# A change to a kernel

A Trainium2 kernel in raw Bass. Each change is traced through the code before it is run; then its result is given, and at the end why.

## The inputs

From the reference program:

~~~python
D_MODEL = 1024
BATCH = 1
SEQ = 1024
DEPTH = 1
DEC_BATCH = 1
DEC_SEQ = 32
PAST_LEN = 2048
CHUNK = 64
N_META = 16
Q_BLOCK = 128
EPS = 1e-6
NEG = -1e30
MLA_HEADS = 8
QK_NOPE = 64
QK_ROPE = 32
V_DIM = 64
Q_LORA = 256
KV_LORA = 128
ROPE_BASE = 10000.0
ATTN_SCALE = (QK_NOPE + QK_ROPE) ** -0.5
MLA_DIM = MLA_HEADS * V_DIM
MLA_COLS = Q_LORA + KV_LORA + QK_ROPE
RWKV_HEADS = 8
RWKV_HEAD = 64
RWKV_DIM = RWKV_HEADS * RWKV_HEAD
DECAY_LORA = 64
AAA_LORA = 64
GATE_LORA = 128
LNX_EPS = 64e-5
RWKV_COLS = 3 * RWKV_DIM + DECAY_LORA + AAA_LORA + GATE_LORA
IN_COLS = MLA_COLS + RWKV_COLS
MIX_DIM = MLA_DIM + RWKV_DIM
D_FF = -(-8 * D_MODEL // (3 * 256)) * 256
kernel_name = 'hymba_mla_rwkv7_streaming_step'
~~~

The reference program's inputs, by name, type and shape:

~~~text
x_prompt: float32 [1, 1024, 1024]
x_sample: float32 [1, 32, 1024]
cache_kv_latent: float32 [1, 2048, 128]
cache_k_rope: float32 [1, 2048, 32]
state_wkv: float32 [1, 8, 64, 64]
state_shift: float32 [1, 1792]
meta_tokens: float32 [16, 1024]
norm_mix_g: float32 [1024]
w_in: float32 [1024, 2208]
q_norm_g: float32 [256]
w_q_up: float32 [256, 768]
kv_norm_g: float32 [128]
w_kv_up: float32 [128, 1024]
qn_nope_g: float32 [64]
qn_rope_g: float32 [32]
kn_nope_g: float32 [64]
kn_rope_g: float32 [32]
attn_out_g: float32 [512]
mu_shift: float32 [1792]
w0: float32 [512]
w2: float32 [64, 512]
a0: float32 [512]
a2: float32 [64, 512]
g2: float32 [128, 512]
k_k: float32 [512]
k_a: float32 [512]
r_k: float32 [8, 64]
lnx_g: float32 [512]
lnx_b: float32 [512]
w_out: float32 [1024, 1024]
norm_ffn_g: float32 [1024]
w_gate: float32 [1024, 2816]
w_up: float32 [1024, 2816]
w_down: float32 [2816, 1024]
~~~

## The kernel

This version passes the check below. Parts that the changes do not touch are left out, as marked.

~~~python
import numpy as np
from contextlib import ExitStack
import concourse.bass as bass
from concourse import mybir
F32 = mybir.dt.float32
ALU = mybir.AluOpType
ACT = mybir.ActivationFunctionType
AX = mybir.AxisListType
P = 128
D = 1024
KD = D // P
SEQ, META, SAMPLE, PAST = 1024, 16, 32, 2048
CHUNK = 64
TILES = SEQ // P + 1
SAMPLE_ROW = CHUNK
H = 8
NOPE, ROPE, VD = 64, 32, 64
QKD = NOPE + ROPE
QL, KVL = 256, 128
MLA = QL + KVL + ROPE
RW = 512
LORA = 64
GATE = 128
RCOLS = 3 * RW + 2 * LORA + GATE
# ... lines 25 to 28 left out
TOK = SEQ + SAMPLE
# ... lines 30 to 89 left out
def bcast(ap, axis, n):
    shape = list(ap.shape)
    shape.insert(axis, n)
    return ap.unsqueeze(axis).broadcast_to(shape)
def layer_inputs(nc, g, io, phase):
    sb, sem = phase.sb, g.sem
    pb, psum = g.pb, g.psum
# ... lines 97 to 102 left out
    mixed = [sb(f"mixed{i}", [P, RCOLS]) for i in range(2)]
    wq = sb("wq", [P, QL // P, H * QKD])
    wkv = sb("wkv", [P, H * (NOPE + VD)])
    k_new = sb("k_new", [QKD, H, SAMPLE])
    q_new = sb("q_new", [QKD, H, SAMPLE])
# ... lines 108 to 116 left out
    krn = sb("krn", [P, 3, ROPE])
    kr = sb("kr", [P, ROPE])
    st24 = sb("st24", [P, 24])
    n8 = sb("n8", [P, 8])
# ... lines 121 to 127 stand in the diff
    k96 = area[:, 0:768].rearrange("p (h d) -> p h d", h=H)
    q96 = area[:, 768:1536].rearrange("p (h d) -> p h d", h=H)
    sqk = area[:, 1536:2048].rearrange("p (h d) -> p h d", h=H)
    sqq = area[:, 2048:2816].rearrange("p (h d) -> p h d", h=H)
    rope2 = area[:, 1536:2048].rearrange("p (a h d) -> p a h d", a=2, h=H)
    qts = area[0:QKD, 1536:2560].rearrange("p (h n) -> p h n", h=H)
    kts = area[0:QKD, 2816:3840].rearrange("p (h n) -> p h n", h=H)
# ... lines 135 to 162 left out
    yb = sb("yb", [P, RW])
    ysq = sb("ysq", [P, RW])
    bv = sb("bv", [P, RW])
    rwT = sb("rwT", [P, 4, P])
    SP_ = sb("state_p", [P, 4, CHUNK])
    SS_ = sb("state_s", [P, 4, CHUNK])
# ... lines 169 to 172 left out
    CT, HQ, LAST = PAST // P, H * SAMPLE, TILES - 1
# ... lines 174 to 178 left out
    wT, krT, sqa, sqb, qr, ones = split(flat(wsl[1]), H * P, CT // 4 * P, RW, RW, HQ, P)
# ... lines 180 to 182 left out
    cT, krc, r8, wT = (x.rearrange("p (t n) -> p t n", n=n) for x, n in ((cT, P), (krc, ROPE), (r8, 8), (wT, P)))
# ... lines 184 to 192 left out
    def v_(name):
        a, w = VEC[name]
        return vec[:, a:a + w]
# ... lines 196 to 200 left out
    heads = lambda ap: ap.rearrange("p (h n) -> p h n", h=H)
    eye8 = bcast(c_("eye"), 1, H)
    half = ROPE // 2
# ... lines 204 to 210 stand in the diff
        st_lat st_kv st_rw st_end init_ok w_sl0 w_sl1 w_sl2 dve_run act_run pool_run dve_once act_once pool_once
        cache_in cnew_in wT_ps wT_ok qn_ps qa_ok qr_ok krT_ps krT_ok kn_ps sq_ok red_ok ms_ok r_ok s_ps
        s1_ok sc_ok ct_ps ct_ok new_ok fill mx_ok end_ps top_ok diag_ok sub_ok e_ok inv_ok pcn_ok pct_ok
        asq_ok am_ok ar_ok as_ok at_ok""".split()
    s = {n: sem(n) for n in names}
    def tab(t):
        a = CON["rope"][0] + t * 2 * ROPE
        return con[:, a:a + 2 * ROPE]
# ... lines 219 to 229 left out
    def _(sp):
# ... lines 231 to 233 left out
        for n in range(SLOTS):
            sp.dma_start(wsl[n][:, :, :], io.w_in[n]).then_inc(s[f"w_sl{n}"], 16)
# ... lines 236 to 242 stand in the diff
            sp.dma_start(io.rwT[:, :, t * P:(t + 1) * P], rwT[:, :, :]).then_inc(s["st_rw"], 16)
        def shift(f):
            b = f % 2
            pr, sh = proj[b][:, MLA:], mixed[b]
            sp.wait_ge(s["p_ok"], f * IPC + IPC)
            if f == 0:
                sp.wait_ge(s["init_ok"], 1)
                sp.dma_start(proj[b][P - 1:P, MLA:], proj[b][META - 1:META, MLA:]).then_inc(s["sh_in"], 16)
                for a in (0, CHUNK):
                    sp.dma_start(sh[a + 16:a + CHUNK, :], pr[a + 15:a + CHUNK - 1, :]).then_inc(s["sh_in"], 16)
                    sp.dma_start(sh[a + 1:a + 16, :], pr[a:a + 15, :]).then_inc(s["sh_in"], 16)
                sp.dma_start(sh[CHUNK:CHUNK + 1, :], io.state_shift).then_inc(s["sh_in"], 16)
                sp.dma_start(io.shift_s, pr[SAMPLE_ROW + SAMPLE - 1:SAMPLE_ROW + SAMPLE, :]).then_inc(s["sh_in"], 16)
                return
            if f >= 2:
                sp.wait_ge(s["Y_ps"], f - 1)
                sp.wait_ge(s["bonv_ok"], f - 1)
# ... lines 260 to 272 left out
        def step(t):
# ... lines 274 to 283 left out
            if f < TILES:
                sp.wait_ge(s["kr_ok"], f + 1)
                if f == 0:
                    sp.dma_start(io.c_p[0:META, :], lat[0:META, QL:]).then_inc(s["st_lat"], 16)
                    sp.dma_start(io.kr_p[0:META, :], kr[0:META, :]).then_inc(s["st_lat"], 16)
                    sp.dma_start(io.c_s, lat[SAMPLE_ROW:SAMPLE_ROW + SAMPLE, QL:]).then_inc(s["st_lat"], 16)
                    sp.dma_start(io.kr_s, kr[SAMPLE_ROW:SAMPLE_ROW + SAMPLE, :]).then_inc(s["st_lat"], 16)
                else:
                    a = f * P + META - P
                    sp.dma_start(io.c_p[a:a + P, :], lat[:, QL:]).then_inc(s["st_lat"], 16)
                    sp.dma_start(io.kr_p[a:a + P, :], kr[:, :]).then_inc(s["st_lat"], 16)
                sp.wait_ge(s["v_ok"], f + 1)
                sp.wait_ge(s["kts_ok"], f + 1)
                if f == 0:
                    sp.dma_start(v_rows[0:META], vst[0:META]).then_inc(s["st_kv"], 16)
                    sp.dma_start(io.kT[:, :, 0:META], kts[:, :, 0:META]).then_inc(s["st_kv"], 16)
                    sp.wait_ge(s["qts_ok"], 1)
                else:
# ... lines 302 to 304 left out
                    sp.wait_ge(s["qts_ok"], f + 1)
                    sp.dma_start(io.qT[:, :, (f - 1) * P:f * P], qts).then_inc(s["st_kv"], 16)
        for t in range(-1, TILES):
            step(t)
        sp.dma_start(io.shift_p, proj[LAST % 2][P - 1:P, MLA:]).then_inc(s["st_end"], 16)
# ... lines 310 to 320 left out
    def _(pe):
# ... lines 322 to 325 left out
        class Fill:
            def __init__(self, p):
                self.p, self.u, self.means = p, 0, 0
            def __call__(self, n):
# ... lines 330 to 335 left out
                for u in range(self.u, self.u + n):
                    piece, part = u // 4, u % 4
# ... lines 338 to 351 left out
        def ssq(p, fill):
            if p >= TILES:
                return
            if fill.u % 4 == 0 and p >= 2:
                pe.wait_ge(s["p_ok"], fill.p * IPC + fill.u // 4)
            fill.means = p + 1
            pe.wait_ge(s["xs_ok"], p + 1)
            if p:
                pe.wait_ge(s["mean_ok"], p)
            mm(pb[0][:, 400:401], xs[:, :], c_("one")).then_inc(s["ssq_ps"], 1)
        def transposes_lat(f):
            if f >= TILES:
                return
            pe.wait_ge(s["lat_ok"], f + 1)
            if f:
                pe.wait_ge(s["GKm_ok"], f)
            for j in range(3):
                last = pe.transpose(pb[4][:, j * P:(j + 1) * P], lat[:, j * P:(j + 1) * P], ident)
            last.then_inc(s["latT_ps"], 1)
        def transposes_rw(t):
            pe.wait_ge(s["rw_ok"], t + 1)
# ... lines 373 to 392 left out
        def up(f):
# ... lines 394 to 400 left out
            pe.wait_ge(s["z_ok"], f + 1)
            pe.wait_ge(s["az_ok"], f + 1)
# ... lines 403 to 405 left out
            last.then_inc(s["up_ps"], 1)
        def transposes_k(f):
# ... lines 408 to 413 stand in the diff
            last.then_inc(s["kT_ps"], 1)
        def transposes_q(f):
            if f >= TILES:
                return
            pe.wait_ge(s["q96_ok"], f + 1)
            for h in range(H):
                last = pe.transpose(pb[6 + h // 4][0:QKD, h % 4 * P:(h % 4 + 1) * P], q96[:, h, :], ident)
            last.then_inc(s["qT_ps"], 1)
        def cum(f):
            if f >= TILES:
                return
            pe.wait_ge(s["sig_ok"], f + 1)
            pe.wait_ge(s["kts_ok"], f + 1)
            mm(pb[4][:, :], c_("cum_inc"), sig[:, :])
            pe.wait_ge(s["qts_ok"], f + 1)
# ... lines 429 to 472 left out
        def level_t(t, i):
            pe.wait_ge(s["Ls_ok"], t * n_lv + i + 1)
            pe.wait_ge(s["E_ok"], t * (n_lv + 1) + i + 1)
            if i == 0 and t:
                pe.wait_ge(s["yc_ok"], t)
            for h in range(H):
                w = slice(h // 2 * 64, h // 2 * 64 + 64)
                for c in range(2):
                    last = mm(pb[1 + h % 2][own(h, c), w], Ls[i % 2][chunk(c), h, :], Em[chunk(c), h, :])
            last.then_inc(s["T1_ps"], 1)
        def level_ed(t, i):
# ... lines 484 to 490 stand in the diff
                    q = own(h, c)
                    last = mm(pb[1 + h % 2][chunk(c), w], Dm[q, h, :], T1h[q, h, :])
# ... lines 493 to 495 left out
        def values(t):
            V = heads(mixed[t % 2][:, 2 * RW:3 * RW])
# ... lines 498 to 556 left out
        def gate(t):
            pe.wait_ge(s["S_ok"], 2 * t + 2)
            mm(pb[3][:, :], loraT[t % 2][:, P:2 * P], g2[:, :]).then_inc(s["gate_ps"], 1)
# ... lines 560 to 586 left out
        def sample_keys(t, k):
# ... lines 588 to 598 left out
            mm(A[:, :], cT[:, k, :], wkv[:, :].rearrange("p (h n) -> p h n", h=H)[:, :, 0:NOPE]).then_inc(s["kn_ps"], 1)
            if k < 2:
                pe.wait_ge(s["D_ok"], LAST * n_lv + 1)
# ... lines 602 to 606 left out
            if k % 4 == 3:
# ... lines 608 to 610 left out
                else:
                    pe.wait_ge(s["rwT_ok"], LAST)
# ... lines 613 to 615 left out
        def sample_top():
            pe.wait_ge(s["ct_ok"], CT // 4)
            pe.wait_ge(s["mx_ok"], CT + 1)
            for f in range(2):
                last = pe.transpose(bank_c[:, f * P:(f + 1) * P], mx[:, f * P:(f + 1) * P], ident)
            last.then_inc(s["end_ps"], 1)
            pe.wait_ge(s["diag_ok"], 2)
            for f in range(2):
                last = mm(banks_b[0][:, f * P:(f + 1) * P], ones, diag[:, f, :])
            last.then_inc(s["end_ps"], 1)
# ... lines 626 to 634 left out
        def sample_heads():
# ... lines 636 to 640 left out
            for h in range(H):
                last = mm(banks_b[0][0:SAMPLE, h * VD:(h + 1) * VD], pcT[:, h * SAMPLE:(h + 1) * SAMPLE],
                          wkv[:, h * P + NOPE:(h + 1) * P])
# ... lines 644 to 646 left out
                last = pe.transpose(banks_b[1][:, j * SAMPLE:(j + 1) * SAMPLE], at_s[:, j * P:(j + 1) * P], ident[0:SAMPLE, 0:SAMPLE])
            last.then_inc(s["end_ps"], 1)
        pe.wait_ge(s["con_in"], 32)
# ... lines 650 to 656 stand in the diff
        transposes_lat(0)
        F(4)
        transposes_lora(0)
        F(2)
        lora(0)
        F(2)
        up(0)
        F(4)
        F(2)
        transposes_k(0)
        F(2)
        transposes_q(0)
        ssq(2, F)
        F(2)
        cum(0)
        F(2)
        transposes_x(0)
        F(2)
        scores_b(0)
        F.rest()
        scores_k(0)
        for t in range(TILES):
            f = t + 1
            F = Fill(t + 2)
            level_t(t, 0)
            F(2)
            sample_setup(t, 0)
# ... lines 684 to 694 stand in the diff
            level_ed(t, 1)
            F(1)
            transposes_lora(f)
            sample_keys(t, 3)
            level_t(t, 2)
            lora(f)
            F(1)
# ... lines 702 to 706 left out
            level_t(t, 3)
            F(2)
            sample_keys(t, 6)
            level_ed(t, 3)
            F(1)
            sample_keys(t, 7)
            level_t(t, 4)
            F(1)
# ... lines 715 to 718 left out
            F(2)
            sample_keys(t, 9)
            absorb(t)
            transposes_k(f)
            F(1)
            sample_keys(t, 10)
# ... lines 725 to 738 stand in the diff
            sample_keys(t, 14)
            outputs(t)
            gate(t)
            F(1)
            sample_keys(t, 15)
            scores_b(f)
            F(2)
            scores_k(f)
            F.rest()
        sample_top()
        sample_mix()
        transposes_rw(LAST)
        sample_heads()
    @block.scalar
    def _(act):
        run = Run(act, "act_run")
        copy = lambda out, in_, **k: act.activation(out, in_, ACT.Copy, **k)
        four = lambda bank: bank.rearrange("p (h n) -> p h n", h=4)
        def piece(p, n):
            if p >= TILES:
                return
            at = p * IPC + n
            if n == 0:
                act.wait_ge(s["rstd_ok"], p + 1)
                if p >= 1:
                    act.wait_ge(s["sh_in"], shifted(p - 1))
                if p >= 2:
                    act.wait_ge(s["xr_ok"], p - 1)
                    act.wait_ge(s["xv_ok"], p - 1)
            act.wait_ge(s["ip_ps"], at + 1)
            copy(proj[p % 2][:, n * IPW:(n + 1) * IPW], pb[0][:, 0:IPW], scale=rstd[p % 2][:, 0:1]).then_inc(s["p_ok"], 1)
            if at + SLOTS < TILES * IPC:
                act.dma_start(wsl[at % SLOTS][:, :, :], io.w_in[(at + SLOTS) % IPC]).then_inc(s[f"w_sl{at % SLOTS}"], 16)
        def squares_lat(f):
# ... lines 773 to 780 left out
            act.activation(junk[:, 0:ROPE], pr[:, QL + KVL:MLA], ACT.Square, accum_out=st3[:, 2:3]).then_inc(s["lat_ssq"], 1)
        def latents(f):
            if f >= TILES:
                return
            act.wait_ge(s["latT_ps"], f + 1)
            copy(latT, pb[4][:, 0:QL + KVL]).then_inc(s["latT_ok"], 1)
        def rw_out(t):
# ... lines 788 to 790 left out
            copy(rwT[:, :, :], pb[5 if t < LAST else 3][:, :].rearrange("p (j n) -> p j n", j=4)).then_inc(s["rwT_ok"], 1)
        def lora_in(f):
# ... lines 793 to 797 left out
            copy(lw[:, LORA:P], xm[:, 3 * RW + LORA:3 * RW + P]).then_inc(s["lw_ok"], 1)
            act.activation(sg, xm[:, 3 * RW + P:], ACT.Tanh, scale=0.5).then_inc(s["sg_e"], 1)
        def lora_out(f):
# ... lines 801 to 803 left out
            copy(loraT[f % 2][:, :], pb[6][:, 0:2 * P]).then_inc(s["loraT_ok"], 1)
        def sigmoids(f):
            if f >= TILES:
                return
            act.wait_ge(s["z_ok"], f + 1)
            act.activation(sig[:, :], sig[:, :], ACT.Tanh, scale=0.5).then_inc(s["z_e"], 1)
            act.wait_ge(s["az_ok"], f + 1)
            act.activation(av[:, :], av[:, :], ACT.Tanh, scale=0.5).then_inc(s["a_e"], 1)
# ... lines 812 to 816 left out
        def growth(f):
            if f >= TILES:
                return
            act.wait_ge(s["sig_ok"], f + 1)
            act.activation(aA[f % 2][:, :], sig[:, :], ACT.Exp, scale=DECAY).then_inc(s["eA_ok"], 1)
        def up_out(f):
            if f >= TILES:
                return
            act.wait_ge(s["up_ps"], f + 1)
            kv = [four(pb[4 + i][:, :]) for i in range(2)]
            qp = [four(pb[6 + i][:, 0:384]) for i in range(2)]
            run(act.activation(sqk[:, 0:4, :], kv[0][:, :, 0:NOPE], ACT.Square))
            act.activation(sqk[:, 4:8, :], kv[1][:, :, 0:NOPE], ACT.Square).then_inc(s["sqk_ok"], 1)
            run(act.activation(sqq[:, 0:4, :], qp[0], ACT.Square))
# ... lines 831 to 836 stand in the diff
            act.wait_ge(s["kT_ps"], f + 1)
            run(copy(kts[:, 0:4, :], four(pb[4][0:QKD, :])))
            copy(kts[:, 4:8, :], four(pb[5][0:QKD, :])).then_inc(s["kts_ok"], 1)
        def queries_out(f):
# ... lines 841 to 848 stand in the diff
                copy(k_new[:, :, :], kts[:, :, SAMPLE_ROW:SAMPLE_ROW + SAMPLE]).then_inc(s["act_once"], 1)
                last = copy(q_new[:, :, :], qts[:, :, SAMPLE_ROW:SAMPLE_ROW + SAMPLE])
            last.then_inc(s["qts_ok"], 1)
        def decays(f):
# ... lines 853 to 855 left out
            act.activation(kK[f % 2][:, :], pb[4][:, :], ACT.Exp, scale=-1.0).then_inc(s["kK_e"], 1)
            act.activation(rR[:, :], pb[4][:, :], ACT.Exp).then_inc(s["rR_e"], 1)
            act.activation(pc[f % 2][:, :], pb[6][:, 0:8], ACT.Exp).then_inc(s["pc_ok"], 1)
        def x_out(f):
# ... lines 860 to 862 left out
            run(copy(XT[:, 0], pb[4][:, :].rearrange("p (a n) -> p a n", a=4)))
            copy(XT[:, 1], pb[5][:, :].rearrange("p (a n) -> p a n", a=4)).then_inc(s["XT_act"], 1)
        def l_out(f):
# ... lines 866 to 868 left out
            run(copy(Lraw[:, 0::2, :], four(pb[6][:, 0:256])))
            copy(Lraw[:, 1::2, :], four(pb[7][:, 0:256])).then_inc(s["Lraw_ok"], 1)
        def e_out(t, i):
            act.wait_ge(s["ED_ps"], t * n_lv + i + 1)
            copy(by_pair(Em), y_ps).then_inc(s["E_ok"], 1)
        def values_out(t):
            act.wait_ge(s["GKV_ps"], t + 1)
            act.wait_ge(s["ED_ps"], t * n_lv + n_lv)
            copy(GKV[:, :, :], heads(pb[3][:, :])).then_inc(s["GKV_ok"], 1)
        def absorbed(t):
            act.wait_ge(s["AT_ps"], t + 1)
# ... lines 880 to 886 stand in the diff
            if i < 2:
                act.wait_ge(s["wT_ps"], i + 1)
                copy(wT[:, 4 * i:4 * i + 4, :], four(pb[0][:, :])).then_inc(s["wT_ok"], 1)
            else:
                act.wait_ge(s["krT_ps"], 1)
                copy(krT, pb[0][:, :].rearrange("p (i n) -> p i n", i=CT // 4)).then_inc(s["krT_ok"], 1)
                for r in (slice(0, 32), slice(64, 96)):
                    copy(qr[r, :], q_new[NOPE:, :, :].rearrange("p h n -> p (h n)")).then_inc(s["qr_ok"], 1)
        def sample_squares(t, k):
            if t != LAST:
# ... lines 897 to 901 left out
            if k % 4 == 3:
# ... lines 903 to 906 left out
                copy(cn[:, 4 * i:4 * i + 4, 0:KVL], four(bank_c[:, :])).then_inc(s["ct_ok"], 1)
        def sample_weights():
            for i, (a, b) in enumerate(groups):
                act.wait_ge(s["sub_ok"], i + 1)
                act.activation(score(a, b), score(a, b), ACT.Exp, scale=ATTN_SCALE).then_inc(s["e_ok"], 1)
# ... lines 912 to 914 left out
        latents(0)
        lora_in(0)
        piece(1, 0)
        lora_out(0)
        piece(1, 1)
# ... lines 920 to 923 left out
        piece(1, 2)
        keys_out(0)
        piece(1, 3)
        queries_out(0)
        decays(0)
        piece(1, 4)
        x_out(0)
        l_out(0)
        piece(1, 5)
        for t in range(TILES):
            f, p = t + 1, t + 2
            squares_lat(f)
# ... lines 936 to 945 stand in the diff
            e_out(t, 1)
            sample_squares(t, 3)
            lora_out(f)
            piece(p, 1)
# ... lines 950 to 960 left out
            piece(p, 2)
# ... lines 962 to 970 left out
            sample_squares(t, 11)
            piece(p, 3)
# ... lines 973 to 983 stand in the diff
        rw_out(LAST)
        act.wait_ge(s["end_ps"], HEADS)
        act.activation(junk_s, banks_b[0][0:SAMPLE, :], ACT.Square, accum_out=norm[0:SAMPLE, :]).then_inc(s["asq_ok"], 1)
    @block.gpsimd
    def _(pool):
        run = Run(pool, "pool_run")
        tt = pool.tensor_tensor
# ... lines 991 to 993 left out
        def square_x(p):
# ... lines 995 to 1002 left out
            tt(xt[b][:, :, :], xt[b][:, :, :], bcast(gmix[:, :], 2, P), ALU.mult).then_inc(s["x_scaled"], 1)
# ... lines 1004 to 1012 left out
        def level_mask(t, i):
# ... lines 1014 to 1022 left out
            tt(Ls[i % 2][:, :, :], Lraw[:, :, :], bcast(c_("levels")[:, i * 64:(i + 1) * 64], 1, H), ALU.mult).then_inc(s["Ls_ok"], 1)
        r_cols, k_cols, v_cols = (slice(i * RW, (i + 1) * RW) for i in range(3))
# ... lines 1025 to 1033 left out
        def keys(f):
# ... lines 1035 to 1037 left out
            tt(kk[:, :], mixed[f % 2][:, k_cols], v_("k_k"), ALU.mult).then_inc(s["kkr_ok"], 1)
# ... lines 1039 to 1050 left out
        def products(f):
            if f >= TILES:
                return
            xm = mixed[f % 2]
            pool.wait_ge(s["a_ok"], f + 1)
# ... lines 1056 to 1059 left out
            run(tt(tmp[:, :], xm[:, r_cols], v_("r_k"), ALU.mult))
            tt(tmp[:, :], tmp[:, :], keff[:, :], ALU.mult).then_inc(s["rk_ok"], 1)
        def receptance(f):
            if f >= TILES:
                return
            pool.wait_ge(s["A_ok"], f + 1)
            tt(rR[:, :], rR[:, :], mixed[f % 2][:, r_cols], ALU.mult).then_inc(s["R_ok"], 1)
        def bonus(t):
# ... lines 1068 to 1074 stand in the diff
            pool.wait_ge(s["ip_ps"], TILES * IPC)
            pool.memset(cn[:, CT, :], 0.0).then_inc(s["fill"], 1)
            pool.memset(ones, 1.0).then_inc(s["fill"], 1)
            pool.wait_ge(s["fill"], 2)
            pool.memset(cn[:, :, KVL:], 1.0).then_inc(s["fill"], 1)
        def sample_norms(t, first, n):
            if t != LAST:
# ... lines 1082 to 1086 left out
        pool.memset(mixed[0][0:1, :], 0.0).then_inc(s["pool_once"], 1)
        pool.wait_ge(s["pool_once"], 2)
        pool.sem_inc(s["init_ok"], 1)
        pool.wait_ge(s["con_in"], 32)
# ... lines 1091 to 1097 stand in the diff
        keys(0)
        key_norms(0)
        mixes_v(0)
# ... lines 1101 to 1134 left out
    def _(dve):
        run = Run(dve, "dve_run")
        tt, ts, stt = dve.tensor_tensor, dve.tensor_scalar, dve.scalar_tensor_tensor
        red = lambda out, in_: dve.tensor_reduce(out, in_, AX.X, ALU.add)
        four = lambda bank: bank.rearrange("p (h n) -> p h n", h=4)
        def named(ins, name, value):
            ins.then_inc(s[name], 1)
            dve.wait_ge(s[name], value)
        def x_sum(p):
            if p >= TILES:
                return
            dve.wait_ge(s["x_squared"], p + 1)
            if p:
                dve.wait_ge(s["ssq_ps"], p)
            red(xs[:, :], xsq[:, :, :].rearrange("p k n -> p n k")).then_inc(s["xs_ok"], 1)
        def row_mean(p):
            if p >= TILES:
                return
            dve.wait_ge(s["ssq_ps"], p + 1)
            if p:
                dve.wait_ge(s["rstd_ok"], p)
            ts(mean_sq[:, :], pb[0][:, 400:401], 1.0 / D, EPS, ALU.mult, ALU.add).then_inc(s["mean_ok"], 1)
# ... lines 1157 to 1162 left out
        def lats(f):
# ... lines 1164 to 1169 left out
            run(stt(lat[:, 0:QL], pr[:, 0:QL], st3[:, 0:1], v_("q_norm_g"), ALU.mult, ALU.mult))
            named(stt(lat[:, QL:], pr[:, QL:QL + KVL], st3[:, 1:2], v_("kv_norm_g"), ALU.mult, ALU.mult), "lat_ok", f + 1)
        def rope_key(f):
# ... lines 1173 to 1181 stand in the diff
            xm, pr = mixed[f % 2][:, cols], proj[f % 2][:, MLA:][:, cols]
            run(tt(xm, xm, pr, ALU.subtract))
            run(tt(xm, xm, v_("mu_shift")[:, cols], ALU.mult))
# ... lines 1185 to 1196 left out
        def lora_add(f):
# ... lines 1198 to 1200 left out
            named(tt(sig[:, :], pb[7][:, :], v_("w0"), ALU.add), "z_ok", f + 1)
            named(tt(av[:, :], pb[6][:, :], v_("a0"), ALU.add), "az_ok", f + 1)
# ... lines 1203 to 1208 left out
        def rates(f):
            if f >= TILES:
                return
            dve.wait_ge(s["z_e"], f + 1)
            last = ts(sig[:, :], sig[:, :], 0.5, 0.5, ALU.mult, ALU.add)
            if f == 0:
                last.then_inc(s["dve_once"], 1)
                dve.wait_ge(s["dve_once"], 2)
                last = ts(sig[:, :], sig[:, :], c_("live"), None, ALU.mult)
            named(last, "sig_ok", f + 1)
            dve.wait_ge(s["a_e"], f + 1)
            named(ts(av[:, :], av[:, :], 0.5, 0.5, ALU.mult, ALU.add), "a_ok", f + 1)
        def qk_sums(f):
            if f >= TILES:
                return
            dve.wait_ge(s["sqk_ok"], f + 1)
            run(red(st24[:, 0:8], sqk))
            dve.wait_ge(s["sqq_ok"], f + 1)
            run(red(st24[:, 8:16], sqq[:, :, 0:NOPE]))
            run(red(st24[:, 16:24], sqq[:, :, NOPE:]))
            run(tt(st24[:, :], st24[:, :], c_("inv24"), ALU.mult))
            ts(st24[:, :], st24[:, :], EPS, None, ALU.add).then_inc(s["st24_ms"], 1)
        def key_mods(f):
# ... lines 1232 to 1235 left out
            named(tt(heads(kk[:, :]), heads(kk[:, :]), bcast(n8[:, :], 2, CHUNK), ALU.mult), "kk_ok", f + 1)
            dve.wait_ge(s["eA_ok"], f + 1)
            stt(aA[f % 2][:, :], kk[:, :], -1.0, aA[f % 2][:, :], ALU.mult, ALU.mult).then_inc(s["kA_ok"], 1)
            run(stt(keff[:, :], av[:, :], -1.0, v_("k_a"), ALU.add, ALU.mult))
            named(stt(keff[:, :], keff[:, :], 1.0, mixed[f % 2][:, RW:2 * RW], ALU.add, ALU.mult), "keff_ok", f + 1)
        def keys(f):
            if f >= TILES:
                return
# ... lines 1244 to 1265 stand in the diff
            if f >= TILES:
                return
# ... lines 1268 to 1270 left out
        def decayed_bk(f):
# ... lines 1272 to 1275 left out
            if f == 0:
                ts(kK[b][:, :], kK[b][:, :], c_("live"), None, ALU.mult).then_inc(s["dve_once"], 1)
                dve.wait_ge(s["dve_once"], 3)
# ... lines 1279 to 1281 left out
        def bonus_sum(f):
# ... lines 1283 to 1285 left out
            named(red(b8[f % 2][:, :], heads(tmp[:, :])), "bon_ok", f + 1)
# ... lines 1287 to 1312 left out
        def level_t(t, i):
            dve.wait_ge(s["T1_ps"], t * n_lv + i + 1)
            named(tt(by_pair(T1h), t_ps, bcast(bcast(c_("eye"), 1, 2), 1, 4), ALU.add), "T1_ok", t * n_lv + i + 1)
# ... lines 1316 to 1327 left out
        def state_out(t, c):
            S = SS_ if t == 0 and c == 1 else SP_
# ... lines 1330 to 1333 left out
            named(tt(S[:, :, :], S[:, :, :], bcast(kept, 2, CHUNK), ALU.mult), "S_ok", n)
        def y_mean(t):
# ... lines 1336 to 1339 left out
            run(ts(y8[:, :], y8[:, :], -1.0 / CHUNK, None, ALU.mult))
            named(tt(yb[:, :].rearrange("p (j a n) -> p j a n", a=2, n=CHUNK), y_ps,
                     bcast(y8[:, :].rearrange("p (j a) -> p j a", a=2), 3, CHUNK), ALU.add), "yc_ok", t + 1)
        def y_var(t):
            dve.wait_ge(s["ysq_ok"], t + 1)
            run(red(v8[:, :], heads(ysq[:, :])))
            ts(v8[:, :], v8[:, :], 1.0 / CHUNK, LNX_EPS, ALU.mult, ALU.add).then_inc(s["v8_ms"], 1)
        def y_out(t):
# ... lines 1348 to 1358 stand in the diff
            dve.wait_ge(s["ip_ps"], TILES * IPC)
            for r in (slice(32, 64), slice(96, 128)):
                dve.tensor_copy(qr[r, :], q_new[NOPE:, :, :].rearrange("p h n -> p (h n)")).then_inc(s["qr_ok"], 1)
# ... lines 1362 to 1366 left out
        def sample_scores(t, k):
            if t != LAST:
                return
            if k < CT:
# ... lines 1371 to 1373 left out
                named(red(r8[:, k, :], heads(sqs[k % 2])), "red_ok", k + 1)
                ts(r8[:, k, :], r8[:, k, :], 1.0 / NOPE, EPS, ALU.mult, ALU.add).then_inc(s["ms_ok"], 1)
# ... lines 1376 to 1382 left out
        def sample_top():
            dve.wait_ge(s["end_ps"], TOP)
            named(dve.tensor_reduce(top, bank_c[:, 0:2 * P].rearrange("p (f n) -> p f n", f=2), AX.X, ALU.max), "top_ok", 1)
            for f in range(2):
                ts(diag[:, f, :], ident, top[:, f:f + 1], None, ALU.mult).then_inc(s["diag_ok"], 1)
        def sample_weights():
            dve.wait_ge(s["end_ps"], SPREAD)
            for a, b in groups:
                tt(score(a, b), score(a, b), bcast(banks_b[0][:, 0:HQ], 1, b - a), ALU.subtract).then_inc(s["sub_ok"], 1)
        def sample_heads():
# ... lines 1393 to 1406 left out
            tt(g.mix_s[:, :, :], banks_b[1][:, 0:P].rearrange("p (j n) -> p j n", j=4), bcast(g_at, 2, SAMPLE), ALU.mult
               ).then_inc(s["at_ok"], 1)
# ... lines 1409 to 1416 stand in the diff
        lats(0)
        rope_key(0)
# ... lines 1419 to 1427 left out
        x_sum(2)
        row_mean(2)
# ... lines 1430 to 1435 left out
        for t in range(TILES):
            f = t + 1
# ... lines 1438 to 1443 stand in the diff
            rope_key(f)
            level_t(t, 1)
# ... lines 1446 to 1450 left out
            level_t(t, 2)
# ... lines 1452 to 1457 left out
            level_t(t, 3)
# ... lines 1459 to 1463 left out
            level_t(t, 4)
# ... lines 1465 to 1467 left out
            sample_setup(t)
            sample_scores(t, 9)
# ... lines 1470 to 1483 stand in the diff
            x_out(f)
            sample_scores(t, 14)
# ... lines 1486 to 1498 stand in the diff
    QT_N, PAIRS = SEQ // P, H // 2
    qT = [sb(f"qT{i}", [P, SEQ]) for i in range(4)]
    kT = [sb(f"kT{i}", [P, KEYS]) for i in range(4)]
    vh = [sb(f"vh{i}", [P, TILES, VD]) for i in range(4)]
    first = [max(0, P * k - CHUNK) for k in range(TILES)]
# ... lines 1504 to 1515 left out
    ones = sb("ones", [P, P])
# ... lines 1517 to 1537 left out
    s = {n: sem("a_" + n) for n in """qk_in0 qk_in1 qk_in2 qk_in3 v_in0 v_in1 v_in2 v_in3 rw_in fixed ones_ok b_ps b_ok a_ps a_ok max_ok
# ... lines 1539 to 1557 left out
    def _(sp):
        def load_qk(head):
            b = head % 4
            sp.dma_start(qT[b][0:QKD, :], io.qT[:, head, :]).then_inc(s[f"qk_in{b}"], 16)
            sp.dma_start(kT[b][0:QKD, :], io.kT[:, head, :]).then_inc(s[f"qk_in{b}"], 16)
# ... lines 1563 to 1585 left out
    def _(pe):
        def maxima(head):
            b = head % 4
            pe.wait_ge(s[f"qk_in{b}"], head // 4 * 32 + 32)
            for u, (t, _, x, y, _) in enumerate(units_a):
# ... lines 1591 to 1593 left out
                elif pos - 2 * NB >= RING:
                    pe.wait_ge(s["a_ok"], pos - 2 * NB - RING + 1)
# ... lines 1596 to 1668 left out
    def _(act):
# ... lines 1670 to 1712 left out
        for t in range(QT_N):
            act.activation(diag[:, t, :], ident, ACT.Copy, scale=norm[:, t:t + 1]).then_inc(s["diag_ok"], 1)
    @block.gpsimd
    def _(pool):
# ... lines 1717 to 1756 left out
        pool.memset(ones[:, :], 1.0).then_inc(s["ones_ok"], 1)
# ... lines 1758 to 1767 left out
    def _(dve):
        def maxima(head):
            for u, (t, slot, x, y, end) in enumerate(units_a):
# ... lines 1771 to 1775 left out
                last.then_inc(s["a_ok"], 1)
            dve.wait_ge(s["a_ok"], head * NA + NA)
# ... lines 1778 to 1808 left out
def tail(nc, g, io, phase):
    sb, sem, pb, con = phase.sb, g.sem, g.pb, g.con
# ... lines 1811 to 1826 left out
    ones = hid_[:, 6 * TOK:6 * TOK + P]
# ... lines 1828 to 2037 left out
    def _(act):
        act.wait_ge(s["ps_done"], 3 * KD)
        act.wait_ge(s["x_in"], 32)
        for k in (0, 1, 4, 5):
            act.wait_ge(s["h_ok"], 3 * k + 3)
            act.activation(uT[:, k, :], hT[:, k, :], ACT.Copy, scale=g_ffn[:, k:k + 1]).then_inc(s["u_hi" if k >= KH else "u_lo"], 1)
        for u in range(UNITS):
            for nh in range(2):
# ... lines 2046 to 2049 left out
                if it == 0:
                    act.wait_ge(s["r_ok"], 1)
                    for t in range(TT_):
                        act.activation(diag[:, t, :], ident, ACT.Copy, scale=row_ms[:, t:t + 1]).then_inc(s["diag_ok"], 1)
# ... lines 2054 to 2057 left out
                act.activation(th[1], part[1][:, :], ACT.Tanh, scale=0.5).then_inc(s["th22"], 1)
                act.wait_ge(s["c11_ok"], n)
                act.activation(th[0], g11[:, :], ACT.Tanh, scale=0.5).then_inc(s["th11"], 1)
                act.wait_ge(s["c21_ok"], n)
                act.activation(th[2], part[2][:, :], ACT.Tanh, scale=0.5).then_inc(s["th21"], 1)
                act.wait_ge(s["c12_ok"], n)
                act.activation(th[3], part[0][:, :], ACT.Tanh, scale=0.5).then_inc(s["th12"], 1)
# ... lines 2065 to 2071 left out
        tt = pool.tensor_tensor
# ... lines 2073 to 2106 left out
    def _(dve):
        tt, stt = dve.tensor_tensor, dve.scalar_tensor_tensor
        def named(ins, name, value):
            ins.then_inc(s[name], 1)
            dve.wait_ge(s[name], value)
        dve.memset(acc, 0.0).then_inc(s["zero"], 1)
        dve.memset(ones, 1.0).then_inc(s["zero"], 1)
# ... lines 2114 to 2246 left out
    def sb(self, name, shape):
        return self.ctx.enter_context(self.nc.sbuf_tensor(name, shape, F32))
# ... lines 2249 to 2264 left out
        g.pb = [psum[:, 512 * i:512 * (i + 1)] for i in range(8)]
# ... lines 2266 to 2276 left out
def kernel(**inputs):
    import concourse.bacc as _bacc
    from concourse.bass_utils import run_bass_kernel_spmd as _run
    a = {n: np.asarray(v) for n, v in inputs.items()}
    T = np.ascontiguousarray
    rows = np.zeros((TILES * P, D), np.float32)
# ... lines 2283 to 2285 left out
    pairs = np.zeros((P, 4, P), np.float32)
    for h in range(H):
        r = slice(CHUNK * (h % 2), CHUNK * (h % 2) + CHUNK)
        pairs[r, h // 2, r] = a["state_wkv"][0, h].T
    ext = {
        "x_tiles": T(rows.reshape(TILES, P, KD, P).transpose(0, 3, 2, 1)),
        "x_cols": T(np.concatenate([a["x_prompt"][0], a["x_sample"][0]]).T.reshape(KD, P, TOK)),
        "w_in": T(a["w_in"].reshape(KD, P, IPC, IPW).transpose(2, 1, 0, 3)),
        "g_mix": T(a["norm_mix_g"].reshape(KD, P).T),
        "con": constants(),
        "vec": np.concatenate([a[n].reshape(-1) for n in VEC]),
# ... lines 2297 to 2302 stand in the diff
        "cache_c": T(a["cache_kv_latent"][0].reshape(PAST // P, P, KVL).transpose(0, 2, 1)),
        "cache_kr": a["cache_k_rope"][0].reshape(PAST // P, P, ROPE),
        "g_attn": T(a["attn_out_g"].reshape(4, P).T),
        "g_ffn": T(a["norm_ffn_g"].reshape(KD, P).T),
        "w_out": T(a["w_out"].reshape(KD, P, KD, P).transpose(2, 1, 0, 3)),
        "w_gate": T(a["w_gate"].reshape(KD, P, FB, P).transpose(2, 1, 0, 3)),
        "w_up": T(a["w_up"].reshape(KD, P, FB, P).transpose(2, 1, 0, 3)),
        "w_down": T(a["w_down"].reshape(FB, P, KD, P).transpose(2, 1, 0, 3)),
    }
    outs = {
        "y": (KD, P, TOK), "c_p": (KEYS, KVL), "kr_p": (KEYS, ROPE), "wkv_p": (P, 4, CHUNK), "shift_p": (1, RCOLS),
        "c_s": (SAMPLE, KVL), "kr_s": (SAMPLE, ROPE), "wkv_s": (P, 4, CHUNK), "shift_s": (1, RCOLS),
    }
    scratch = {"kT": (H, QKD, KEYS), "qT": (H, QKD, SEQ), "v": (TILES, P, H, VD), "rwT": (4, P, TILES * P)}
    nc = _bacc.Bacc("TRN2", target_bir_lowering=False, num_devices=1)
    io = Shared()
    arrays = {}
    io.x_tiles = None
# ... lines 2321 to 2339 left out
~~~

## The check

Each version is built for the chip and then run in the instruction-level simulator with its race detector on. The run must end, and the outputs must be finite and agree with the reference within bounds. A version can fail by a data race, a semaphore race, a deadlock, NaN or inf, wrong values, a read of memory that it has not written, or a refusal by the build. The simulator fills memory that was never written with NaN and refuses most reads of bytes that still belong to an earlier tile. The race detector takes semaphore waits and drains, with what follows from them, as order. Queue order serves between TensorE's matmuls and transposes, except in the row-tile case below; on another engine it does not order a compute instruction's write after an earlier compute instruction's read, whatever the distance. It also counts as data races, when nothing orders them, two engines on one PSUM bank and 32-partition quadrant, reads included; two matmuls from different row tiles of one tiling mode into one bank and quadrant; and two Pool instructions in which different Q7 cores both read or both write the same 16 partitions, the cores being counted from each operand's start partition. A wait on an engine's compute instruction covers its earlier compute instructions. Most reads of SBUF or PSUM bytes last written under another tensor's name are refused, padding included.

## Change 1, to the kernel above

~~~diff
--- before.py
+++ after.py
@@ -121,7 +121,9 @@
     b8 = [sb(f"b8_{i}", [P, 8]) for i in range(2)]
     y8 = sb("y8", [P, 8])
     v8 = sb("v8", [P, 8])
-    g_qk = sb("g_qk", [P, NOPE])
+    g_cols = sb("g_cols", [P, 2])
+    g_q = sb("g_q", [P, 1])
+    tab_q = sb("tab_q", [P, 2, ROPE])
     pc = [sb(f"pc{i}", [P, 8]) for i in range(2)]
     loraT = [sb(f"loraT{i}", [P, 2 * P]) for i in range(2)]
     area = sb("area", [P, 4352])
@@ -204,7 +206,7 @@
     n_lv = len(LEVELS)
     names = """x_in0 x_in1 con_in s_loaded x_squared xs_ok x_scaled ssq_ps mean_ok rstd_ok ip_ps p_ok sh_in
         lat_ssq st3_ms st3_ok lat_ok kr_ok latT_ps latT_ok xl_ok xk_ok xr_ok xv_ok lw_ok sg_e sg_ok loraT_ps loraT_ok lora_ps
-        z_ok az_ok z_e a_e sig_ok a_ok up_ps sqk_ok sqq_ok v_ok st24_ms st24_ok k96_ok q96_ok kT_ps qT_ps kts_ok qts_ok
+        z_ok az_ok z_e a_e sig_ok a_ok up_ps sqk_ok sqq_ok v_ok kr96_ok gate_ok st24_ms st24_ok k96_ok q96_ok kT_ps qT_ps kts_ok qts_ok
         kkr_ok kksq_ok n8_ms n8_ok kk_ok kka_ok keff_ok rk_ok bon_ok cum_ps rR_e kK_e eA_ok kA_ok pc_ok R_ok A_ok B_ok K_ok
         XT_ps XT_act XT_dve G1_ps G2_ps Lraw_ok E_ok D_ok GBm_ok GKm_ok Ls_ok T1_ps T1_ok ED_ps GKV_ps GKV_ok AT_ps AT_ok W_ps W_ok
         SA_ps SA_ok dS_ps S_ok Y_ps bonv_ok yc_ok ysq_ok v8_ms v8_ok gate_ps rw_ok rwT_ps rwT_ok
@@ -236,7 +238,7 @@
         sp.dma_start(xt[1][:, :, :], io.x_tiles[1]).then_inc(s["x_in1"], 16)
         for dst, src in ((vec[:, :], io.vec.partition_broadcast(P)), (w2a2[:, :], io.w2a2), (wq[:, :, :], io.w_q_up),
                          (wkv[:, :], io.w_kv_up), (g2[:, :], io.g2), (SS_[0:64], io.state_wkv[0:64, :, 0:64]),
-                         (SS_[64:], io.state_wkv[64:, :, 64:])):
+                         (SS_[64:], io.state_wkv[64:, :, 64:]), (g_cols[0:QKD, :], io.g_cols)):
             sp.dma_start(dst, src).then_inc(s["s_loaded"], 16)
         def store_rw(t):
             sp.wait_ge(s["rwT_ok"], t + 1)
@@ -408,6 +410,7 @@
             if f >= TILES:
                 return
             pe.wait_ge(s["k96_ok"], f + 1)
+            pe.wait_ge(s["kr96_ok"], f + 1)
             pe.wait_ge(s["v_ok"], f + 1)
             for h in range(H):
                 last = pe.transpose(pb[4 + h // 4][0:QKD, h % 4 * P:(h % 4 + 1) * P], k96[:, h, :], ident)
@@ -484,7 +487,7 @@
             pe.wait_ge(s["T1_ok"], t * n_lv + i + 1)
             pe.wait_ge(s["D_ok"], t * n_lv + i + 1)
             if i == 0 and t:
-                pe.wait_ge(s["rw_ok"], t)
+                pe.wait_ge(s["gate_ok"], t)
             for h in range(H):
                 w = slice(256 + h // 2 * 64, 256 + h // 2 * 64 + 64)
                 for c in range(2):
@@ -650,7 +653,7 @@
         F = Fill(0)
         ssq(0, F)
         F.rest()
-        pe.wait_ge(s["s_loaded"], 16 * 7)
+        pe.wait_ge(s["s_loaded"], 16 * 8)
         F = Fill(1)
         pe.wait_ge(s["p_ok"], IPC)
         ssq(1, F)
@@ -684,11 +687,11 @@
             sample_keys(t, 0)
             level_ed(t, 0)
             sample_keys(t, 1)
+            F(2)
+            transposes_lat(f)
+            level_t(t, 1)
             if t:
                 transposes_rw(t - 1)
-            transposes_lat(f)
-            F(2)
-            level_t(t, 1)
             F(2)
             sample_setup(t, 1)
             sample_keys(t, 2)
@@ -725,14 +728,14 @@
             transposes_q(f)
             F(1)
             state_in(t, 0)
-            ssq(t + 3, F)
+            F(2)
             sample_keys(t, 11)
             state_close(t, 0)
             cum(f)
-            F(1)
             sample_keys(t, 12)
             state_in(t, 1)
             F(2)
+            ssq(t + 3, F)
             sample_keys(t, 13)
             state_close(t, 1)
             transposes_x(f)
@@ -831,6 +834,8 @@
             act.activation(sqq[:, 4:8, :], qp[1], ACT.Square).then_inc(s["sqq_ok"], 1)
             run(copy(vst[:, 0:4, :], kv[0][:, :, NOPE:]))
             copy(vst[:, 4:8, :], kv[1][:, :, NOPE:]).then_inc(s["v_ok"], 1)
+            act.wait_ge(s["kr_ok"], f + 1)
+            copy(k96[:, :, NOPE:], bcast(kr[:, :], 1, H)).then_inc(s["kr96_ok"], 1)
         def keys_out(f):
             if f >= TILES:
                 return
@@ -841,8 +846,10 @@
             if f >= TILES:
                 return
             act.wait_ge(s["qT_ps"], f + 1)
-            run(copy(qts[:, 0:4, :], four(pb[6][0:QKD, :])))
-            last = copy(qts[:, 4:8, :], four(pb[7][0:QKD, :]))
+            if f == 0:
+                act.wait_ge(s["dve_once"], 1)
+            run(copy(qts[:, 0:4, :], four(pb[6][0:QKD, :]), scale=g_q[0:QKD, 0:1]))
+            last = copy(qts[:, 4:8, :], four(pb[7][0:QKD, :]), scale=g_q[0:QKD, 0:1])
             if f == 0:
                 last.then_inc(s["act_once"], 1)
                 act.wait_ge(s["act_once"], 1)
@@ -880,7 +887,13 @@
             copy(AT, psum[:, 512:1536].rearrange("p (c x) -> p c x", c=2)[:, :, 0:256].rearrange("p c (j n) -> p c j n", j=4)).then_inc(s["AT_ok"], 1)
         def y_square(t):
             act.wait_ge(s["yc_ok"], t + 1)
+            if t:
+                act.wait_ge(s["rw_ok"], t)
             act.activation(ysq[:, :], yb[:, :], ACT.Square).then_inc(s["ysq_ok"], 1)
+        def gate_out(t):
+            act.wait_ge(s["gate_ps"], t + 1)
+            act.wait_ge(s["v8_ms"], t + 1)
+            copy(ysq[:, :], pb[3][:, :]).then_inc(s["gate_ok"], 1)
         def sample_setup(t, i):
             if t != LAST - 1:
                 return
@@ -936,10 +949,10 @@
             sample_squares(t, 0)
             e_out(t, 0)
             sample_squares(t, 1)
+            piece(p, 0)
+            latents(f)
             if t:
                 rw_out(t - 1)
-            latents(f)
-            piece(p, 0)
             sample_setup(t, 0)
             sample_squares(t, 2)
             lora_in(f)
@@ -973,11 +986,12 @@
             sample_squares(t, 12)
             decays(f)
             sample_squares(t, 13)
+            piece(p, 4)
             x_out(f)
             sample_squares(t, 14)
-            piece(p, 4)
             sample_squares(t, 15)
             y_square(t)
+            gate_out(t)
             l_out(f)
             piece(p, 5)
         sample_weights()
@@ -1068,7 +1082,8 @@
             pool.wait_ge(s["bon_ok"], t + 1)
             if t:
                 pool.wait_ge(s["rw_ok"], t)
-            tt(heads(bv[:, :]), heads(mixed[t % 2][:, v_cols]), bcast(b8[t % 2][:, :], 2, CHUNK), ALU.mult).then_inc(s["bonv_ok"], 1)
+            run(tt(heads(bv[:, :]), heads(mixed[t % 2][:, v_cols]), bcast(b8[t % 2][:, :], 2, CHUNK), ALU.mult))
+            tt(bv[:, :], bv[:, :], v_("lnx_b"), ALU.add).then_inc(s["bonv_ok"], 1)
         def sample_fill(t):
             if t != LAST - 1:
                 return
@@ -1091,7 +1106,7 @@
         square_x(0)
         row_factor(0)
         square_x(1)
-        pool.wait_ge(s["s_loaded"], 16 * 7)
+        pool.wait_ge(s["s_loaded"], 16 * 8)
         row_factor(1)
         lat_norms(0)
         mixes_r(0)
@@ -1173,9 +1188,12 @@
             if f >= TILES:
                 return
             tb = tab(f)
+            run(tt(tab_q[:, :, :], tb.rearrange("p (a n) -> p a n", a=2), bcast(v_("qn_rope_g"), 1, 2), ALU.mult))
             run(stt(krn[:, 0, :], proj[f % 2][:, QL + KVL:MLA], st3[:, 2:3], v_("kn_rope_g"), ALU.mult, ALU.mult))
             run(tt(krn[:, 1, :], krn[:, 0, :], tb[:, 0:ROPE], ALU.mult))
             run(tt(krn[:, 2, :], krn[:, 0, :], tb[:, ROPE:], ALU.mult))
+            if f:
+                dve.wait_ge(s["kr96_ok"], f)
             run(tt(kr[:, 0:half], krn[:, 1, 0:half], krn[:, 2, half:], ALU.add))
             named(tt(kr[:, half:], krn[:, 1, half:], krn[:, 2, 0:half], ALU.add), "kr_ok", f + 1)
         def mix(f, cols, ok):
@@ -1244,22 +1262,18 @@
             kv = [four(pb[4 + i][:, :]) for i in range(2)]
             dve.wait_ge(s["st24_ok"], f + 1)
             dve.wait_ge(s["v_ok"], f + 1)
-            for i in range(2):
-                run(tt(k96[:, 4 * i:4 * i + 4, 0:NOPE], kv[i][:, :, 0:NOPE], bcast(st24[:, 4 * i:4 * i + 4], 2, NOPE), ALU.mult))
-            named(dve.tensor_copy(k96[:, :, NOPE:], bcast(kr[:, :], 1, H)), "k96_ok", f + 1)
+            run(tt(k96[:, 0:4, 0:NOPE], kv[0][:, :, 0:NOPE], bcast(st24[:, 0:4], 2, NOPE), ALU.mult))
+            named(tt(k96[:, 4:8, 0:NOPE], kv[1][:, :, 0:NOPE], bcast(st24[:, 4:8], 2, NOPE), ALU.mult), "k96_ok", f + 1)
         def queries(f):
             if f >= TILES:
                 return
-            tb = tab(f)
             qp = [four(pb[6 + i][:, 0:384]) for i in range(2)]
             for i in range(2):
                 run(tt(q96[:, 4 * i:4 * i + 4, 0:NOPE], qp[i][:, :, 0:NOPE], bcast(st24[:, 8 + 4 * i:12 + 4 * i], 2, NOPE), ALU.mult))
                 run(tt(q96[:, 4 * i:4 * i + 4, NOPE:], qp[i][:, :, NOPE:], bcast(st24[:, 16 + 4 * i:20 + 4 * i], 2, ROPE), ALU.mult))
-            run(tt(q96[:, :, 0:NOPE], q96[:, :, 0:NOPE], bcast(g_qk[:, :], 1, H), ALU.mult))
-            run(tt(q96[:, :, NOPE:], q96[:, :, NOPE:], bcast(v_("qn_rope_g"), 1, H), ALU.mult))
             rot = q96[:, :, NOPE:]
-            run(tt(rope2[:, 0], rot, bcast(tb[:, 0:ROPE], 1, H), ALU.mult))
-            run(tt(rope2[:, 1], rot, bcast(tb[:, ROPE:], 1, H), ALU.mult))
+            run(tt(rope2[:, 0], rot, bcast(tab_q[:, 0], 1, H), ALU.mult))
+            run(tt(rope2[:, 1], rot, bcast(tab_q[:, 1], 1, H), ALU.mult))
             run(tt(rot[:, :, 0:half], rope2[:, 0, :, 0:half], rope2[:, 1, :, half:], ALU.add))
             named(tt(rot[:, :, half:], rope2[:, 0, :, half:], rope2[:, 1, :, 0:half], ALU.add), "q96_ok", f + 1)
         def decayed_a(f):
@@ -1348,11 +1362,10 @@
             dve.wait_ge(s["v8_ok"], t + 1)
             run(tt(heads(yb[:, :]), heads(yb[:, :]), bcast(v8[:, :], 2, CHUNK), ALU.mult))
             run(tt(yb[:, :], yb[:, :], v_("lnx_g"), ALU.mult))
-            run(tt(yb[:, :], yb[:, :], v_("lnx_b"), ALU.add))
             dve.wait_ge(s["bonv_ok"], t + 1)
             run(tt(yb[:, :], yb[:, :], bv[:, :], ALU.add))
-            dve.wait_ge(s["gate_ps"], t + 1)
-            named(tt(yb[:, :], yb[:, :], pb[3][:, :], ALU.mult), "rw_ok", t + 1)
+            dve.wait_ge(s["gate_ok"], t + 1)
+            named(tt(yb[:, :], yb[:, :], ysq[:, :], ALU.mult), "rw_ok", t + 1)
         def sample_setup(t):
             if t != LAST - 1:
                 return
@@ -1409,8 +1422,8 @@
         x_sum(0)
         row_mean(0)
         x_sum(1)
-        dve.wait_ge(s["s_loaded"], 16 * 7)
-        tt(g_qk[:, :], v_("qn_nope_g"), v_("kn_nope_g"), ALU.mult).then_inc(s["dve_once"], 1)
+        dve.wait_ge(s["s_loaded"], 16 * 8)
+        tt(g_q[0:QKD, :], g_cols[0:QKD, 0:1], g_cols[0:QKD, 1:2], ALU.mult).then_inc(s["dve_once"], 1)
         dve.wait_ge(s["dve_once"], 1)
         row_mean(1)
         lat_means(0)
@@ -1438,6 +1451,8 @@
             level_t(t, 0)
             sample_scores(t, 0)
             lat_means(f)
+            if t:
+                y_out(t - 1)
             lats(f)
             level_d(t, 0)
             sample_scores(t, 1)
@@ -1470,14 +1485,14 @@
             absorbed(t)
             sample_scores(t, 10)
             state_in(t, 0)
-            x_sum(t + 3)
             sample_scores(t, 11)
             state_out(t, 0)
-            row_mean(t + 3)
+            x_sum(t + 3)
             decayed_a(f)
             sample_scores(t, 12)
             state_in(t, 1)
             decayed_bk(f)
+            row_mean(t + 3)
             sample_scores(t, 13)
             state_out(t, 1)
             bonus_sum(f)
@@ -1486,13 +1501,12 @@
             y_mean(t)
             sample_scores(t, 15)
             sample_scores(t, 16)
+            y_var(t)
             masks_b(f)
-            y_var(t)
             masks_k(f)
-            if t == LAST:
-                sample_top()
-                sample_weights()
-            y_out(t)
+        sample_top()
+        sample_weights()
+        y_out(LAST)
         sample_heads()
 def prompt_attention(nc, g, io, phase):
     sb, sem, pb, con = phase.sb, g.sem, g.pb, g.con
@@ -2297,6 +2311,7 @@
         "w_q_up": T(a["w_q_up"].reshape(QL // P, P, H * QKD).transpose(1, 0, 2)),
         "w_kv_up": a["w_kv_up"],
         "w2a2": np.concatenate([a["w2"], a["a2"]]),
+        "g_cols": T(np.stack([np.concatenate([a[n].reshape(-1), np.ones(ROPE, np.float32)]) for n in ("qn_nope_g", "kn_nope_g")], axis=1)),
         "g2": a["g2"],
         "state_wkv": pairs,
         "state_shift": a["state_shift"],
~~~

### Trace

1. Hunks in diff order.
- Buffers: `g_qk` [P,64] goes; `g_cols` [P,2], `g_q` [P,1] and `tab_q` [P,2,32] come.
- Names: `kr96_ok`, `gate_ok`.
- SP: an eighth `s_loaded` DMA, into `g_cols[0:96]`.
- PE: `transposes_k` also waits `kr96_ok`. `level_ed` at i=0 waits `gate_ok` instead of `rw_ok`. `s_loaded` goes to 128. `transposes_rw(t - 1)` moves behind `level_t(t, 1)`, one `F(2)` moves up, and `ssq(t + 3)` moves behind `state_in(t, 1)`.
- ACT: `up_out` copies `kr` into `k96`. `queries_out` scales by `g_q`. `y_square` waits `rw_ok`. New `gate_out` copies bank 3 to `ysq`. `piece(p,0)`, `rw_out` and `piece(p,4)` are reordered.
- Pool: `bonus` adds `lnx_b`; `s_loaded` 128.
- DVE: `tab_q` is built in `rope_key`; `keys`, `queries` and `y_out` shrink; `g_q` is computed; `y_out(t-1)`, `x_sum`, `row_mean` and `y_var` move.
- Host: `g_cols` array.

2. Load count. The tuple had vec, w2a2, wq, wkv, g2 and two SS_ entries, which is 7. It now has 8, so 128 is the full count. The PE, Pool and DVE waits become `16 * 8`. The host stacks two vectors of 64+32 on axis 1, giving [96,2], which matches `g_cols[0:QKD, :]`. How `io` names are bound is left out. SBUF growth is a few bytes.

3. `g_q`. DVE writes rows 0..95 after `s_loaded` 128 and increments `dve_once`. Rows 64..95 are 1·1. ACT waits `dve_once` ≥ 1 before `scale=g_q[0:QKD, 0:1]`, which reads only those rows. Later `dve_once` values 2 and 3 come from the same engine after a wait on 1, so no other increment can meet the wait first. A [P,1] scale pointer is a normal ACTIVATE operand.

4. Arithmetic of q. After transposition partitions are head dims, so row scaling by qn·kn replaces the old column product for 0..63, and rope rows get 1. For rope, the old `rot * g * tab` is elementwise before the halves are swapped. `tab_q = tab * g` over [P,2,32] gives the same products. `q_new` copies from the scaled `qts`, as it copied gained values before. The sums in `qk_sums` come from ungained PSUM as before.

5. `tab_q` lifetime. `rope_key(f)` writes it under `run`, and `queries(f)` reads it on the same engine in instructions that are themselves run-waited or named. `rope_key(f+1)` comes after them, so both directions have waits. Its first use is after the `s_loaded` wait.

6. `k96` rope columns. Could ACT overwrite columns that `transposes_k(f-1)` still reads? `keys_out(f-1)` on ACT waited `kT_ps` f before `up_out(f)`. Could DVE overwrite `kr` under the copy? `rope_key(f)` waits `kr96_ok` f, which was incremented by `up_out(f-1)` one iteration earlier. PE waits `kr96_ok` f+1 as well as `k96_ok`. Other views of `area` are among lines left out.

7. `ysq` has two uses. For t=1: `y_square(1)` waits `rw_ok` 1, so `y_out(0)` has read the gate copy. `y_var(1)` reduces and increments `v8_ms` 2. `gate_out(1)` waits `v8_ms` 2, then overwrites. `y_out(1)` waits `gate_ok` 2. Every RAW and WAR pair has a semaphore.

8. Bank 3. `gate(t)` writes it, ACT reads it after `gate_ps`. The next `level_ed(t+1, 0)` waits `gate_ok` t+1. Which matmuls there touch bank 3 is in lines left out, but the reader that `rw_ok` covered is now exactly covered by `gate_ok`. `transposes_rw(LAST)` also uses bank 3, after `rw_ok`, which follows `gate_ok`. The PSUM rule of the Trainium skill, guard by bank and quadrant, is met at the printed places.

9. Does `y_out(t-1)` in the next iteration close a cycle? It needs `v8_ok`, `bonv_ok` t and `gate_ok` t. `gate_out(t-1)` needs `gate_ps` and `v8_ms`, both from iteration t-1. PE needs `rw_ok` t only at `transposes_rw(t-1)`, behind `level_t(t,1)`. Before that, `level_ed(t,0)` needs `T1_ok`, named by DVE ahead of `y_out`. DVE's `level_d(t,0)` is behind `y_out`, which does not need it. No cycle on printed lines. Pool's `bonus(t)` waits `rw_ok` t; its place in Pool's loop is left out. A place before the mask that feeds `level_t(t,0)` would be fatal, but nothing printed shows that.

10. `yb` and `bv`. `bonus(t)` writes `bv` after `rw_ok` t and run-waits between its two instructions. `lnx_b` is added once, to `bv`, and the sum is unchanged: (y·g) + (bonus + b). The wait of `y_mean` against the transposes of `yb` is in lines left out; those transposes still precede `outputs(t)` on PE.

11. Fill and bank 0. In the prologue, 4+2+2+4+2+2 = 16 parts precede `ssq(2, F)`, a piece boundary. In the loop the printed calls before the old `ssq` are 2+2+2+1+1+2+1+1+2+1+1 = 16, if the omitted lines have no fill. The new place adds 2+2, so u = 20, again a boundary, and an ssq with `first_mm` cannot clear the bits of an open piece. `ssq` waits `p_ok` at p·IPC+5, that is `piece(p,4)`. ACT now has that before `x_out(f)`, while PE has `ssq` before `transposes_x(f)`. In the old ACT order that would have been a cycle; the moved line breaks it. Parts after ssq are 1+2+rest from 20.

12. DVE around it. `x_sum(t+3)` follows `state_out(t,0)` and gives `xs_ok`. PE `state_in(t,1)`, `F(2)` and `ssq` follow. `row_mean` then waits `ssq_ps`, after `decayed_bk`, which needs `kK_e` from `decays(f)`. ACT has `decays` before `piece(p,4)`. The chain is acyclic. `fill.means = p + 1` is set for later fill; the reading line is left out.

13. `piece(p,0)` before `rw_out(t-1)`. It needs `ip_ps` of u=4; both `F(2)` now precede `transposes_lat`, so PE reaches it without `latents`. It also waits `sh_in` of shift t+1. If SP stored rwT of t-1 before that shift, a cycle would arise; that order lies in omitted lines. `shift` itself waits `Y_ps` and `bonv_ok` of the earlier tile only.

14. Bank 5. `up(f)` and `sample_keys(LAST, 3)` come after the moved `transposes_rw`; printed code has `pe.wait_ge(s["rwT_ok"], LAST)` there, and `rw_out` on ACT precedes `sample_squares(t, 3)`. `transposes_lat` keeps its own `GKm_ok` wait for bank 4.

15. Ending. `sample_top` and `sample_weights` still precede `y_out(LAST)`. PE runs `sample_top`, `sample_mix`, then `transposes_rw(LAST)`. ACT passes `gate_out(LAST)` on `v8_ms` from `y_var(LAST)`, before `masks_b`. No cycle.

16. No fault is found in printed lines. The riskiest new access is `gate_out` overwriting `ysq`, closed by `act.wait_ge(s["v8_ms"], t + 1)` and, for the next square, `act.wait_ge(s["rw_ok"], t)`. The remaining risk is a deadlock through the omitted Pool or SP order. The forecast is a pass.

Verdict before the run: it passes the check (chance of passing: 77 in 100).

### Result

The version passed the check.

## Why change 1 passed

A near version deadlocked:

~~~text
DeadlockException: Deadlock detected!
simulate(): machine quiescent with 9 timeline(s) still parked — deadlock:
  Core 0: PE waits for ACT, ACT waits for PE.
  Core 0: PE is stuck at I-979 (EventSemaphore, just before kernel.py:325): p_ok (Sem111) is 16 and must be >= 17. ACT I-6094 (Activation, kernel.py:758) would add 1, but comes 2 instructions after I-6090, where ACT is stuck; 37 more instructions would add to it.
  Core 0: ACT is stuck at I-6090 (Activation, kernel.py:758): XT_ps (Sem169) is 1 and must be >= 2. PE I-1018 (Matmult, kernel.py:442) would add 1, but comes 34 instructions after I-979, where PE is stuck; 7 more instructions would add to it.
[cut]
~~~

From that version to this one:

~~~diff
--- before.py
+++ after.py
@@ -987,7 +987,7 @@
             decays(f)
             sample_squares(t, 13)
+            piece(p, 4)
             x_out(f)
             sample_squares(t, 14)
-            piece(p, 4)
             sample_squares(t, 15)
             y_square(t)
~~~

The easiest place to break was the moved `ssq(t + 3, F)`. It now stands at u = 20, because `F(2)` follows both `state_in` calls. With six pieces per tile (`piece(1, 0)` to `piece(1, 5)`), its wait at t = 0 is `fill.p * IPC + fill.u // 4` = 2·6 + 5 = 17. The seventeenth `p_ok` comes from `piece(2, 4)`.

On PE this wait stands before `transposes_x(f)`, whose `XT_ps` increment `x_out(f)` on ACT needs. ACT must therefore issue `piece(p, 4)` ahead of `x_out(f)`, as the change does. Its input is ready: PE has issued 20 parts, which is five pieces.

The near version differs only in leaving `piece(p, 4)` behind `sample_squares(t, 14)`, after `x_out(f)`. There PE stopped on `p_ok` 16 against 17, and ACT stopped on `XT_ps` 1 against 2; each increment lay behind the other engine's stuck instruction. The rule comes from the code and the message: each engine issues in program order, so a wait must not need an increment queued behind a wait on itself.

The other risk, `ysq` holding first squares and then the gate, is closed by `v8_ms` before `gate_out` and `rw_ok` before the next square.

The trace in hindsight. The forecast was right, and step 11 decided it: it counted u = 20, tied the wait to `piece(p,4)`, and said that in the old ACT order there "would have been a cycle". The near run shows that cycle at 17.

Step 13 is false in "waits `Y_ps` and `bonv_ok` of the earlier tile only": `shift` first waits `p_ok` at `f * IPC + IPC`, the six pieces of its own tile. For f = t+1 those were issued one iteration earlier, so no cycle follows.

Steps 6, 8, 9, 10 and 13 left doubts in omitted lines (views of `area`, bank 3 matmuls, Pool's place for `bonus`, the wait of `y_mean`, SP's store order). The pass settles them for the simulator; no run on a chip is shown.

To carry over. When a wait on one engine moves past a producer, count the value it waits for, find the instruction on the other engine that gives that increment, and check that it is not queued behind a wait on something the first engine issues later.
